# A change to a kernel

A Trainium2 kernel in raw Bass. Each change is traced through the code before it is run; then its result is given, and at the end why.

## The inputs

From the reference program:

~~~python
D_MODEL = 1024
BATCH = 1
SEQ = 512
DEPTH = 2
CTX_LEN = 256
GRID_W = 64
EPS = 1e-6
ROPE_BASE = 10000.0
Q_BLOCK = 128
f32 = jnp.float32
H_A = 4
DH_A = 64
DV_A = 2 * DH_A
A_W = H_A * DV_A
H_B = 4
DH_B = 128
B_W = H_B * DH_B
GDN_CHUNK = 64
CONV_K = 5
H_C = 8
DH_C = 128
WIN_R = 8
WIN_C = 16
MIX_ODD = H_C * DH_C
MIX_EVEN = A_W + B_W
EVEN_IN = 3 * A_W + 4 * B_W + 4 * H_B
EVEN_CUTS = [A_W, 2 * A_W, 3 * A_W, 3 * A_W + 3 * B_W, 3 * A_W + 4 * B_W]
FF_HIDDEN = ((8 * D_MODEL // 3 + 255) // 256) * 256
N_EVEN = (DEPTH + 1) // 2
N_ODD = DEPTH // 2
N_MIXERS = 3
PLE_DIM = 256
D_FF = 4 * D_MODEL
RMS_EPS = 1e-6
SC_WIDTH = 3
ATTN_HEAD_DIM = 128
ATTN_HEADS_PER_GROUP = D_MODEL // ATTN_HEAD_DIM
DILATED_PATTERNS = ((128, 1), (512, 4), (2048, 16))
N_ATTN_GROUPS = len(DILATED_PATTERNS)
ROPE_THETA = 500000.0
ROPE_DIM = ATTN_HEAD_DIM // 4
D_RNN = 1280
N_LRU_BLOCKS = 10
LRU_BLOCK = D_RNN // N_LRU_BLOCKS
LRU_CONV_WIDTH = 4
LRU_C = 8.0
_drawn_inputs = setup_inputs
def setup_inputs(seed=0):
    out = dict(first_inputs(seed))
    for name, value in second_inputs(seed + 1).items():
        if name != "x":
            out[name + "_2"] = value
    return out
def setup_inputs(seed=0):
    import zlib
    import numpy as np
    out = dict(_drawn_inputs(seed))
    spreads = {}
    factors = {'norm_mix': 7.424,
     'norm_ffn': 4.554,
     'diff_qk_gain': 8.0,
     'diff_lambda': 8.0,
     'diff_subln': 52.936,
     'gdn_norm': 8.0,
     'na_qk_gain': 8.0,
     'na_rpb': 64.0,
     'norm_ple_2': 200.0,
     'norm_mix_2': 7.492,
     'norm_mlp_2': 33.485,
     'p_2': 8.0,
     'attn_w_qkv_2': 3.185,
     'attn_w_o_2': 3.198,
     'ple_w_gate_2': 8.0,
     'ple_w_proj_2': 8.0}
    for name, (base, spread) in spreads.items():
        noise = np.random.default_rng([zlib.crc32(name.encode()), seed]).standard_normal(out[name].shape)
        drawn = base * np.exp(spread * noise) if base else spread * noise
        out[name] = __import__('jax').numpy.asarray(drawn.astype(out[name].dtype))
    for name, factor in factors.items():
        out[name] = (out[name] * factor).astype(out[name].dtype)
    return out
~~~

## The kernel

This version passes the check below. Parts that the changes do not touch are left out, as marked.

~~~python
from contextlib import ExitStack
import numpy as np
import concourse.bass as bass
from concourse import mybir
P = 128
D = 1024
KD = D // P
LAT, CTX = 512, 256
T = LAT + CTX
NT = T // P
HD = 128
FF = 2816
# ... lines 13 to 15 left out
GRID = 64
H_EVEN, H_ODD = 4, 8
# ... lines 18 to 23 left out
QUARTER = [(slice(0, 32), slice(32, 64)), (slice(96, 128), slice(64, 96))]
CORNER = [(slice(64, 128), slice(0, 64)), (slice(0, 64), slice(64, 128))]
BIGM = 1.0e30
LN_EPS = 1e-6
# ... lines 28 to 35 stand in the diff
ACT = mybir.ActivationFunctionType
AX = mybir.AxisListType.X
ds = bass.ds
def shape_constants():
    c = {}
    p = np.arange(P)
    c["ident"] = np.eye(P)
    c["ones"] = np.ones((P, P))
    c["sel32"] = (p[:, None] % 32 == np.arange(34)[None]) * 1.0
    c["half"] = (p[:, None] // 64 == p[None, :] // 64) * 1.0
    r = np.zeros((P, P))
    e = np.arange(0, P, 2)
    r[e + 1, e] = -1.0
# ... lines 49 to 58 stand in the diff
    ok4 = p[None, :] <= p[:, None]
    ok16 = ok4 & ((p[:, None] - p[None, :]) % 4 == 0)
    c["dil"] = np.concatenate([np.where(ok4, 0.0, -BIGM), np.where(ok16, 0.0, -BIGM)], 1)
    inv = np.float32(10000.0) ** (-np.arange(16, dtype=np.float32) / np.float32(16))
    t = np.arange(LAT)
    row, col = (t // GRID).astype(np.float32), (t % GRID).astype(np.float32)
    ang = np.concatenate([row[:, None] * inv, col[:, None] * inv], 1)
# ... lines 66 to 83 left out
    for name, width in parts:
# ... lines 85 to 94 left out
CONST_AT, CONST_N = offsets(CONST_PARTS)
COL_AT, COL_N = offsets(COL_PARTS)
# ... lines 97 to 103 left out
FILLS, BUFS, _f, _b = {}, {}, 0, 0
for _name, _nf, _nb in LINEAR:
    FILLS[_name], BUFS[_name] = _f, _b
# ... lines 107 to 128 left out
def views(nc, ctx):
# ... lines 130 to 134 left out
    big = sb("arena", BIG)
    const, cols = sb("const", CONST_N), sb("cols", COL_N)
    sq, rs = sb("square", 2 * T), sb("rstd", 2 * T)
    small = sb("small", SMALL)
    psl = ctx.enter_context(nc.psum_tensor("ps_lin", [P, 2, 1024], F32))
    psc = ctx.enter_context(nc.psum_tensor("ps_c", [P, 1024], F32))
    psd = ctx.enter_context(nc.psum_tensor("ps_d", [P, 1024], F32))
    def cut(t, at, *dims):
        n = int(np.prod(dims))
        v = t[:, at:at + n]
        if len(dims) == 2:
            v = v.rearrange("p (a b) -> p a b", a=dims[0])
        if len(dims) == 3:
            v = v.rearrange("p (a b c) -> p a b c", a=dims[0], b=dims[1])
        return v
# ... lines 150 to 226 left out
    for name, width in (("down0", T), ("down1", LAT)):
        m["DOWN"][name] = (m["HID"], width, m["STR"]["up" + name[-1]],
                           pair_sums(m["HID"], width, lambda p: (h, 1152 * p) if p < 5 else (big, 16896 + 1152 * (p - 5))))
    for name in ("mdown0", "mdown1"):
        m["DOWN"][name] = (m["HIDM"], LAT, mlp,
# ... lines 232 to 238 stand in the diff
    m["FS"], m["CT"], m["RS2"] = cut(big, 0, 6, LAT), cut(big, 3072, 2, LAT), cut(big, 9216, LAT)
    m["DQ"], m["DR"] = cut(big, 22528, 2, LAT), cut(big, 3072, 6, LAT)
    m["DV"], m["WV0"] = cut(big, 6144, 3, LAT), cut(big, 0, KD, P)
    m["DPT"] = cut(big, 7680, NT, P)
    m["DSB"] = cut(big, 8448, 4, T)
    m["DC"], m["DS"], m["DT"] = cut(big, 11520, LAT), cut(big, 12032, LAT), cut(big, 12544, 4, LAT)
    m["band"] = cut(big, 14592, (2 * NRES - 1) * P)
# ... lines 246 to 252 stand in the diff
SUMS = KD - 2
GATE_PIECES = KD + 2
MM_COUNT = {n: KD + i for i, n in enumerate(NORMS)}
ACC_COUNT = {n: SUMS * i for i, n in enumerate(NORMS)}
# ... lines 257 to 267 left out
class Chain:
    def __init__(self, eng, sem):
        self.eng, self.sem, self.n, self.steps = eng, sem, 0, 0
# ... lines 271 to 275 left out
    def loop(self, count, per, body, first=0):
        start = self.n
        with self.eng.Fori(first, count) as i:
            self.n, before = start + (i - first) * per, self.steps
            body(i)
            assert self.steps - before == per, (self.steps - before, per)
        self.n = start + (count - first) * per
def parts(width):
    return [(0, LAT)] + ([(LAT, width)] if width > LAT else [])
def network(nc, a):
    with ExitStack() as ctx:
        m = views(nc, ctx)
        s = Sems(nc, ctx)
        X, H, O, psl, psc, psd = (m[k] for k in ("X", "H", "O", "psl", "psc", "psd"))
        ident, ones, WC, WR = m["ident"], m["ones"], m["WC"], m["WR"]
        def whole(ps):
            return [(ps[:, u:v], u, v) for u, v in parts(T)]
        SIDE = whole(psd)
        CYB, YCYB = ([v[:, u:u + 512] for u in (0, 512)] for v in (psl[:, 0, :], psl[:, 1, :]))
        def four(v, g):
# ... lines 296 to 305 left out
        def made(n, i, first=False):
# ... lines 307 to 309 left out
        def _(sp):
            def load(dst, src, sem):
                sp.dma_start(dst, src).then_inc(sem, 16)
# ... lines 313 to 320 left out
            for i, sem in enumerate(mod_in):
                load(m["W0"][:, i, :].rearrange("p (k n) -> p k n", k=KD), first_mod[:, :, i * LAT:(i + 1) * LAT], sem)
# ... lines 323 to 343 left out
            def all_done(name):
                n = [x[0] for x in LINEAR].index(name)
                nxt = LINEAR[n + 1][0] if n + 1 < len(LINEAR) else "end"
                def f(sl):
                    if sl == 0:
                        sp.wait_ge(buf_full[0], BUFS[nxt])
                        sp.wait_ge(buf_full[1], BUFS[nxt])
                return f
            def half_done(name):
                n = [x[0] for x in LINEAR].index(name)
                nxt = LINEAR[n + 1][0]
                def f(sl):
                    sp.wait_ge(buf_full[1], BUFS[nxt] - 1 + sl)
# ... lines 357 to 383 left out
            for h in range(H_EVEN):
                n = MOD_STEPS * h
                mod_fill(n + 1)
                if h + 1 < H_EVEN:
                    sp.wait_ge(buf_full[1], BUFS["even_b"] + 2 * h + 1)
# ... lines 389 to 391 left out
                if h + 1 < H_EVEN:
                    sp.wait_ge(buf_full[0], BUFS["even_b"] + 2 * h + 2)
# ... lines 394 to 455 left out
            down_over("down0")
            for k in range(0, KD, 4):
# ... lines 458 to 466 stand in the diff
                if h >= 2:
                    sp.wait_ge(s.a_lin, 2 * h - 2)
                fill_pair(ow, h % 2, [h * P, 1024 + h * P])
            sp.wait_ge(s.a_lin, 2 * H_ODD - 2)
            for k in range(0, KD, 4):
                load(WC[0][:, k:k + 4, :], ow.rearrange("(k p) n -> p k n", p=P)[:, k:k + 4, 3072 - 2 * P:3072], s.v1_in)
# ... lines 473 to 538 left out
            for k in range(KD):
                sp.wait_ge(s.h_new, H_COUNT["final"] - KD + k + 1)
                sp.dma_start(a["out"][:, k, :], H[:, k, 0:LAT]).then_inc(s.stored, 16)
            sp.wait_ge(s.stored, 16 * KD)
        @block.tensor
        def _(pe):
            mm = pe.matmul
            def steps(out, pairs):
                for j, (lhs, rhs) in enumerate(pairs):
                    last = mm(out, lhs, rhs, start=(j == 0), stop=(j == len(pairs) - 1))
                return last
            def product(par, c, pairs, width, norm_of=None, conv=False, between=None):
                if not isinstance(c, int) or c > 0:
                    pe.wait_ge(buf_free[par], c)
                for j, (lhs, rhs) in enumerate(pairs):
                    if norm_of in LATE and j == KD - 1:
                        square_sum(norm_of, width)
                    if norm_of:
                        pe.wait_ge(s.h_new, H_COUNT[norm_of] - KD + j + 1)
# ... lines 558 to 565 left out
            def begun(name, n, k0, k1, width):
                if k0 == 0:
                    pe.wait_ge(ring_full[0], 32 * (FILLS[name] + 1))
                    pe.wait_ge(buf_free[n], BUFS[name])
# ... lines 570 to 575 left out
            def cols_phase(name, iters, width, src=H, norm_of=None, conv=False, ahead=0):
                f, b = FILLS[name], BUFS[name]
                def two(i, first):
                    for sl in range(2):
                        pe.wait_ge(ring_full[sl], 32 * (f + i + 1))
                        for n in range(2):
# ... lines 582 to 585 left out
                            product(n, b + 2 * i + sl, [(WC[sl][:, k, n * P:(n + 1) * P], src[:, k, :])
                                                        for k in range(KD)], width,
                                    norm_of=norm_of if head else None, conv=conv and head)
# ... lines 589 to 648 left out
            def strassen(name, width, of, over=True, between=None, own=None):
                inputs_first = of not in LATE
                st, base, ev, half = STRASSEN[name]
                sums, weights, _ = m["STR"][name]
# ... lines 653 to 656 left out
                for q in range(2):
                    pe.wait_ge(buf_free[q], BUFS[name])
# ... lines 659 to 747 left out
                    pe.wait_ge(s.mod_out, n - 1)
                modulate(psl[:, n % 2, 0:LAT], m["W0"][:, n, :].rearrange("p (k n) -> p k n", k=KD))
            pe.wait_ge(s.mod_turn, 4)
            gather(m["ROWS0"])
            cols_phase("even_qk", 2, T, norm_of="mix0")
            def values(b, weights, f=None, norm_of=None, behind_first=None, width=LAT):
                for t in range(NT):
                    pe.wait_ge(buf_free[t % 2], b + t // 2)
                    for k in range(KD):
                        if f is not None and t == 0 and k % 4 == 0:
                            pe.wait_ge(ring_full[k // 4], 32 * (f + 1))
                        if norm_of and t == 0:
                            pe.wait_ge(s.h_new, H_COUNT[norm_of] - KD + k + 1)
                        last = mm(psl[:, t % 2, 0:width], H[:, k, t * P:(t + 1) * P], weights[:, k, :],
                                  start=(k == 0), stop=(k == KD - 1))
                    last.then_inc(buf_full[t % 2], 1)
                    if t == 0 and behind_first is not None:
                        behind_first()
            pe.wait_ge(s.wg_in, 16)
            for u, v in parts(T):
                for k in range(KD):
                    j = k % 4
                    last = mm(psd[32 * j:32 * j + 32, u:v], m["WG"][:, k, :], H[:, k, u:v], start=(k < 4), stop=(k >= 4))
# ... lines 771 to 783 left out
            for q in range(2):
                pe.wait_ge(buf_free[q], BUFS["even_b"])
            pe.wait_ge(s.g_ready, 6)
            PR, PT = m["PR"], m["PT"]
# ... lines 788 to 801 left out
            with pe.Fori(0, H_EVEN) as h:
# ... lines 803 to 811 left out
                for j, (q, ps) in enumerate([("QN", psc[:, 0:LAT]), ("KN", psc[:, LAT:2 * LAT])]):
                    pe.wait_ge(s.d_norm, 2 * h + j + 1)
                    mm(ps, m["rotA"], m[q][:, 0:LAT], start=True, stop=True).then_inc(s.d_rot, 1)
# ... lines 815 to 865 left out
            for q in range(2):
                pe.wait_ge(buf_free[q], BUFS["even_out"])
# ... lines 868 to 1027 left out
            cols_phase("even_out", 2, T, O, ahead=1)
            square_sum("ffn0", T)
            strassen("up0", T, "ffn0")
            pe.wait_ge(s.up_new, KF)
            down_phase("down0")
            square_sum("mix1", T)
            values(BUFS["odd_v"], m["WV"], FILLS["odd_v"], norm_of="mix1")
            pe.wait_ge(s.v1_in, 32)
            values(BUFS["odd_v"] + 3, m["WV1"], width=2 * P)
            NPT, SB = m["NPT"], m["SB"]
            def raw_q(h, out):
                pe.wait_ge(ring_full[h % 2], 32 * (FILLS["near_qk"] + h // 2 + 1))
                steps(out, [(WC[h % 2][:, k, 0:P], H[:, k, 0:LAT]) for k in range(KD)]).then_inc(s.a_lin, 1)
            def raw_k(h, k0, k1):
                for k in range(k0, k1):
                    for u, v in parts(T):
                        last = mm(psd[:, u:v], WC[h % 2][:, k, P:2 * P], H[:, k, u:v], start=(k == 0), stop=(k == KD - 1))
                if k1 == KD:
                    last.then_inc(s.a_lin, 1)
            def late_values(h, t0, t1):
                if t0 == 0:
                    pe.wait_ge(s.v1_in, 64)
                    pe.wait_ge(s.a_ln, 2 * H_ODD)
                    pe.wait_ge(s.a_raw, H_ODD + h + 2)
                c = (h - (H_ODD - 2)) * P
                for t in range(t0, t1):
                    last = steps(psd[:, t * P:(t + 1) * P],
                                 [(H[:, k, t * P:(t + 1) * P], WC[0][:, k, c:c + P]) for k in range(KD)])
                last.then_inc(s.a_lin, 1)
            def mean_square(h, j, out):
                w = (T, LAT)[j]
                pe.wait_ge(s.a_sq, 2 * h + 2 - j)
                for u, v in parts(w):
                    last = mm(out[:, u:v], ones, m["SQ"][:, 1 - j, u:v], start=True, stop=True)
                last.then_inc(s.a_ms, 1)
            def scores(g):
                h, i = g // 4, g % 4
                if i == 0:
# ... lines 1066 to 1089 stand in the diff
            raw_q(1, psc[:, 0:LAT])
            for q in range(2):
                pe.wait_ge(buf_free[q], BUFS["odd_out"])
                mean_square(0, q, psl[:, q, :])
            pe.wait_ge(s.a_raw, 2)
            raw_k(1, 0, 6)
            scores(0)
            raw_k(1, 6, KD)
            scores(1)
            for h in range(H_ODD):
# ... lines 1100 to 1106 stand in the diff
                turn(g)
                scores(g + 3)
                if h + 1 < H_ODD:
# ... lines 1110 to 1118 left out
                if h + 2 < H_ODD:
                    pe.wait_ge(s.a_ln, 2 * h + 4)
                    pe.wait_ge(s.a_raw, 2 * h + 5)
# ... lines 1122 to 1127 left out
                if h + 1 < H_ODD:
                    scores(g + 5)
                if h + 2 < H_ODD:
# ... lines 1131 to 1138 stand in the diff
            strassen("up1", LAT, "ffn1")
            pe.wait_ge(s.up_new, 2 * KF)
            down_phase("down1")
# ... lines 1142 to 1164 left out
            DV, DR, DSB, DPT = m["DV"], m["DR"], m["DSB"], m["DPT"]
            def dil_scores(h, i):
                ps = [psc, psd][i % 2]
# ... lines 1168 to 1285 left out
        def flat(v):
            return v.rearrange("p a b -> p (a b)")
        def by_residue(v):
            return v.rearrange("p (q r) -> p r q", r=NRES)
        def tiles(v):
            return v.rearrange("p (t c) -> p t c", c=P)
# ... lines 1292 to 1297 left out
        def over_tiles(mat, n=NT):
            return mat.unsqueeze(1).to_broadcast([P, n, mat.shape[1]])
        MOD, SQ, RS = m["MOD"], m["SQ"], m["RS"]
        @block.scalar
        def _(act):
# ... lines 1303 to 1313 left out
            def rstd(todo, scale, ready, sem):
# ... lines 1315 to 1317 left out
                for dst, src, count in todo:
                    fn(dst, dst, ACT.Exp, scale=-0.5).then_inc(sem, 1)
# ... lines 1320 to 1332 left out
            def product_copies(name, c):
# ... lines 1334 to 1338 left out
                for i in range(2):
                    act.wait_ge(s.u_m, 7 * n + i + 1)
                    fn(m["DOWN"][name][2][2][i], m["PROD"][2 + i][:, 0:hw], ACT.Copy).then_inc(s.u_copy, 1)
            def square_of(name, width, k):
                if name in DOWN_NORM:
                    act.wait_ge(s.x_down, KD * list(DOWN_NORM).index(name) + k + 1)
                elif name in AFTER:
                    act.wait_ge(buf_free[k % 2], BUFS[AFTER[name]] + k // 2 + 1)
# ... lines 1347 to 1353 left out
                fn(SQ[:, k % 2, 0:width], X[:, k, 0:width], ACT.Square).then_inc(s.n_sq, 1)
            def rstd_of_norm(name, width):
                logs()
                act.wait_ge(s.n_mm, MM_COUNT[name])
                r = RS[:, 0, 0:width]
                chain(fn(r, psc[:, 0:width], ACT.Ln, bias=m["eps"], scale=1.0 / D))
                fn(r, r, ACT.Exp, scale=-1.0 if name in ("mlp2", "mlp3") else -0.5).then_inc(s.n_rs, 1)
            def shifts(name, width):
                if name in MODS:
                    l, w = MODS[name]
# ... lines 1364 to 1371 stand in the diff
            for q in range(2):
                fn(m["SC"][:, :, q], m["v_c"][:, q * KD:(q + 1) * KD], ACT.Silu).then_inc(s.cc_ready, 1)
# ... lines 1374 to 1379 left out
            fn(m["GR"], psd[:, 0:T], ACT.Copy).then_inc(s.g_act, 1)
            def even_values(t):
                act.wait_ge(buf_full[0], BUFS["even_v"] + t // 2 + 1)
                fn(m["V"][:, t, :], psl[:, 0, 0:LAT], ACT.Copy).then_inc(buf_free[0], 1)
# ... lines 1384 to 1388 left out
            fn(m["e_la"], m["e_la"], ACT.Ln, bias=1.0).then_inc(s.g_act, 1)
            fn(m["nalog"], m["rows"][:, 256:264], ACT.Exp).then_inc(s.g_act, 1)
            act.wait_ge(s.g_ready, 2)
            fn(m["lam"][:, 0:2], m["lam"][:, 0:2], ACT.Exp).then_inc(s.g_act, 1)
            for t in (2, 4):
                even_values(t)
            PR, PT, Z, NM = m["PR"], m["PT"], m["Z"], m["NM"]
            bb = BUFS["even_b"]
            def later(h, sl):
                act.wait_ge(buf_full[0], bb + 2 * h + sl + 1)
                fn(flat(m["FB"])[:, ds((4 * h + 2 * sl) * T, T)], psl[:, 0, 0:T], ACT.Copy).then_inc(buf_free[0], 1)
            def mod_rows(h, j):
                act.wait_ge(s.mod_mm, 4 + MOD_STEPS * h + j + 1)
                act.wait_ge(s.mod_turn, 4 + MOD_STEPS * h + max(j - 2, 0))
                fn(m["AT"][j % 3], psd[:, LAT:2 * LAT], ACT.Copy).then_inc(s.mod_out, 1)
            def diff_head(h):
                for j in range(2):
                    fn(SQ[:, j, :], flat(m["F"])[:, ds((4 * j + h) * T, T)], ACT.Square).then_inc(s.d_sq, 1)
# ... lines 1407 to 1411 left out
                def exps(i):
                    u0 = 0 if i < 4 else LAT
                    for mp in range(2):
                        act.wait_ge(s.d_max, 12 * h + 2 * i + mp + 1)
                        fn(PR[2 * (i % 2) + mp][:, u0:T], psl[:, mp, u0:T], ACT.Exp, scale=0.125,
                           bias=NM[:, 2 * (i % 2) + mp:2 * (i % 2) + mp + 1],
# ... lines 1418 to 1420 left out
                for i in range(NT):
# ... lines 1422 to 1426 left out
                    if i < 4:
                        fn(PT[:, :, i * P:(i + 1) * P], tiles(psc[:, 0:T]), ACT.Copy).then_inc(s.d_pt, 1)
# ... lines 1429 to 1438 left out
            act.wait_ge(buf_free[1], BUFS["even_b"])
            chain.loop(H_EVEN, 3, diff_head)
            gS, gD = m["gS"], m["gD"]
            def gate_of(h):
                act.wait_ge(s.r_kq, h + 1)
                act.wait_ge(s.r_sq, 2 * h + 2)
                fn(m["gk"][h % 2], flat(m["FB"])[:, (12 + h) * T:(13 + h) * T], ACT.Silu).then_inc(s.r_gate, 1)
# ... lines 1446 to 1462 left out
            def rstd_of_head(n):
                for j in range(2):
                    act.wait_ge(s.r_ln, 2 * n + j + 1)
                    fn(RS[:, j, :], RS[:, j, :], ACT.Exp, scale=-0.5).then_inc(s.r_rs, 1)
            def exp_gate(n):
                act.wait_ge(s.r_gh, n + 1)
                fn(m["eg"][n % 2], m["gh"][n % 2], ACT.Exp).then_inc(s.r_eg, 1)
# ... lines 1470 to 1474 left out
            def exp_decay(n, d):
                act.wait_ge(s.r_diff, 2 * n + d + 1)
                fn(gD[:, d * NT:(d + 1) * NT, :], gD[:, d * NT:(d + 1) * NT, :], ACT.Exp).then_inc(s.r_decay, 1)
# ... lines 1478 to 1488 left out
            def out_rstd(h):
                act.wait_ge(s.r_oln, h + 1)
                fn(RS[:, 0, :], RS[:, 0, :], ACT.Exp, scale=-0.5).then_inc(s.r_ors, 1)
            def delta_head(h):
# ... lines 1493 to 1497 left out
                fn(half(m["bv"], 1), tiles(psl[:, 0, 0:T]), ACT.Copy).then_inc(s.r_vt_out, 1)
# ... lines 1499 to 1501 left out
                fn(m["kt"], tiles(psl[:, 1, 0:T]), ACT.Copy).then_inc(s.r_kt_out, 1)
                if h:
                    out_rstd(h - 1)
                for e in range(1, LEVELS):
                    for g in range(3 if e < LAST else 2):
                        c = 3 * (e - 1) + g
                        act.wait_ge(s.r_cy, R_CY * h + c + 1)
                        if e < LAST:
                            fn(four(gS, g), tiles(CYB[c % 2]), ACT.Copy).then_inc(s.r_cy_out, 1)
                        else:
                            lo, up = CORNER[g]
                            fn(half(gS, g)[up, :, lo], corners(CYB[c % 2][up, :]), ACT.Copy).then_inc(s.r_cy_out, 1)
                    if e == LAST:
                        for d in range(2):
# ... lines 1516 to 1518 left out
                            fn(half(m["gY"], d)[up, :, lo], corners(YCYB[c % 2][up, :]), ACT.Copy).then_inc(s.r_corner, 1)
# ... lines 1520 to 1539 left out
                for d in range(2):
                    act.wait_ge(s.r_w, 2 * h + d + 1)
                    fn(half(m["nwT"], d), tiles(psl[:, d, 0:T]), ACT.Copy).then_inc(s.r_w_out, 1)
                if n is not None:
                    exp_decay(n, 1)
                for i in range(NT):
                    for d in range(2):
                        act.wait_ge(s.r_u, 12 * h + 2 * i + d + 1)
                        fn(m["gu"][:, d, :], psc[:, d * 512:d * 512 + P], ACT.Copy).then_inc(s.r_u_out, 1)
            act.wait_ge(buf_free[1], BUFS["even_out"])
# ... lines 1550 to 1570 left out
            def strassen(name, width, then=None, loop=True):
# ... lines 1572 to 1575 left out
                def slot(i, sl):
# ... lines 1577 to 1581 left out
                    fn(c3, m3, ACT.Copy).then_inc(s.u_copy, 1)
                    act.wait_ge(s.u_m, made(n, 4, first))
                    fn(c4, m4, ACT.Copy).then_inc(s.u_copy, 1)
# ... lines 1585 to 1604 left out
            norm("mix1", T)
            for r in range(2):
                for t in (0, 2, 4):
# ... lines 1608 to 1619 stand in the diff
                if h:
                    act.wait_ge(s.a_ms, 2 * h - j)
                fn(SQ[:, j, 0:w], (m["FQ"], m["FK"])[j][:, h % 2, :], ACT.Square).then_inc(s.a_sq, 1)
            def rstd_of(h, j, ps):
# ... lines 1624 to 1626 left out
                r = RS[:, j, 0:(LAT, T)[j]]
                fn(r, ps, ACT.Ln, bias=m["eps"], scale=1.0 / P).then_inc(s.a_ln, 1)
                act.wait_ge(s.a_ln, 2 * h + 2 - j)
# ... lines 1630 to 1646 stand in the diff
            square(0, 1)
            raw(1, 0, psc[:, 0:LAT])
            for q in range(2):
# ... lines 1650 to 1685 left out
            def mlp(l):
# ... lines 1687 to 1689 left out
                def projected(c, ps):
                    act.wait_ge(s.ple_m, KD * l + c + 1)
                    fn(m["PJ"][:, c, :], ps, ACT.Copy).then_inc(s.ple_out, 1)
# ... lines 1693 to 1737 left out
            def turned(h, i):
# ... lines 1739 to 1741 left out
                fn(m["DPT"], tiles(psc[:, 0:T]), ACT.Copy).then_inc(s.l_pt, 1)
            def output(h):
                act.wait_ge(s.l_pv, 4 * h + 4)
                fn(by_residue(flat(O)[:, ds(h * T, LAT)]),
                   psd[:, 0:LAT].rearrange("p (r q) -> p r q", r=NRES), ACT.Copy).then_inc(s.l_o, 1)
            _, base, ev, _ = STRASSEN["dil"]
            def dil_copies(h, g, first):
# ... lines 1749 to 1751 left out
                for i in range(2):
                    fn(m["STR"]["dil"][2][i], m["PRODQ"][2 + i], ACT.Copy).then_inc(s.u_copy, 1)
# ... lines 1754 to 1780 left out
        def _(dve):
            tt, ts, stt = dve.tensor_tensor, dve.tensor_scalar, dve.scalar_tensor_tensor
            mul, add, sub = ALU.mult, ALU.add, ALU.subtract
            chain = Chain(dve, s.dve_step)
            Z, NM, MX, RZ, PR = m["Z"], m["NM"], m["MX"], m["RZ"], m["PR"]
            def copies(name, iters, dst, width):
                b = BUFS[name]
                with dve.Fori(0, iters) as i:
                    for sl in range(2):
                        dve.wait_ge(buf_full[1], b + 2 * i + sl + 1)
                        dve.tensor_copy(flat(dst)[:, ds((4 * i + 2 * sl + 1) * width, width)],
                                        psl[:, 1, 0:width]).then_inc(buf_free[1], 1)
            def norm(name, width, gains, strassen=None):
                n = NORMS.index(name)
                if strassen is not None:
                    weight_sums(strassen, 0, 0)
# ... lines 1797 to 1803 stand in the diff
                        input_differences(strassen, name, width, j)
                    input_sums(strassen, width)
                    weight_sums(strassen, 0, 1)
            def blocks_of_input(j, hw, width):
                return H[:, 2 * j, 0:hw], H[:, 2 * j, hw:width], H[:, 2 * j + 1, 0:hw], H[:, 2 * j + 1, hw:width]
# ... lines 1809 to 1838 left out
            def hidden_sums(name, pairs):
                src, width, _, sums = m["DOWN"][name]
# ... lines 1841 to 2105 left out
            def differences(n, d, places):
# ... lines 2107 to 2111 left out
                stt(half(gD, d), half(gD, d), -1.0, half(gD, d), mul, ALU.min).then_inc(s.r_diff, 1)
            def head_out(h):
# ... lines 2114 to 2117 left out
                tt(flat(O)[:, (4 + h) * T:(5 + h) * T], gv, m["gk"][h % 2], mul).then_inc(s.o_new, 1)
            def by_pair(v):
                return v.rearrange("p (a b) c -> p a b c", a=2)
            def level(e, g):
                rows = m["levels"][:, e, :, :] if g == 1 else m["levels"][:, e, g // 2:g // 2 + 1, :]
                return rows.unsqueeze(2).to_broadcast([P, 2, 2, P])
            def delta_head(h):
# ... lines 2125 to 2139 left out
                for d in range(2):
                    tt(half(m["aqk"], d), tiles(psd[:, 0:T]), half(gD, d), mul).then_inc(s.r_kq_out, 1)
# ... lines 2142 to 2174 left out
                for i in range(NT):
# ... lines 2176 to 2188 left out
                    for d in range(2):
                        t = TILES[d][i]
                        dve.wait_ge(s.r_oT, c + d + 1)
                        o, src = gv[:, t * P:(t + 1) * P], psl[:, d, 512:512 + P]
                        if t in seen:
                            dve.wait_ge(s.r_o, c + d)
                            tt(o, o, src, add).then_inc(s.r_o, 1)
                        else:
                            dve.tensor_copy(o, src).then_inc(s.r_o, 1)
# ... lines 2198 to 2229 left out
            for r in range(2):
                for t in (1, 3, 5):
                    dve.wait_ge(buf_full[1], BUFS["odd_v"] + 3 * r + t // 2 + 1)
                    w = LAT if r == 0 else 2 * P
                    dve.tensor_copy(m["VO"][:, t, r * LAT:r * LAT + w], psl[:, 1, 0:w]).then_inc(buf_free[1], 1)
            dve.wait_ge(s.rb_in, 16 * H_ODD)
            SB, BM, DSB = m["SB"], m["BM"], m["DSB"]
            def normalise(h):
                for j, (q, f) in ((1, ("NKN", "FK")), (0, ("NQN", "FQ"))):
# ... lines 2239 to 2261 stand in the diff
            scale(0)
            for g in range(4 * H_ODD):
# ... lines 2264 to 2272 left out
            def next_input(g):
                return lambda k: ts(H[:, k, 0:LAT], X[:, k, 0:LAT], g(0, k), None, mul).then_inc(s.h_new, 1)
# ... lines 2275 to 2283 left out
            def angles():
# ... lines 2285 to 2298 left out
                ts(DT[:, 2, :], DT[:, 2, :], -pi, pi, ALU.max, ALU.min).then_inc(s.angle, 1)
            def scaled_gate(i, x, y):
                tt(m["GT"][:, i, x:y], m["GT"][:, i, x:y], RS[:, 0, x:y], mul).then_inc(s.ple_rs, 1)
# ... lines 2302 to 2339 left out
            def mlp(l):
# ... lines 2341 to 2344 left out
                def squares(i, sl):
                    dve.wait_ge(s.u_out, 2 * (ev + 2 * i + sl) + 2)
                    for v in tiles_of(i, sl):
                        stt(v, v, 0.0, v, ALU.max, mul).then_inc(s.hid_new, 1)
# ... lines 2349 to 2382 left out
            def conv(k):
# ... lines 2384 to 2392 left out
                tt(O[:, k, 0:LAT], c, gate, mul).then_inc(s.o_conv, 1)
# ... lines 2394 to 2421 left out
            def dil_head(h, first=False):
# ... lines 2423 to 2457 left out
                def maxes(i):
                    ps = [psc, psd][i % 2]
# ... lines 2460 to 2490 left out
        def _(pool):
# ... lines 2492 to 2528 left out
            pool.wait_ge(buf_free[0], BUFS["even_b"])
            pool.wait_ge(buf_free[1], BUFS["even_b"])
            head_values(0)
            def round_(h):
                head_values(h)
                for q in range(2):
                    pool.wait_ge(buf_free[q], BUFS["even_b"] + 2 * h)
# ... lines 2536 to 2539 left out
            def eye(h):
                for d in range(2):
# ... lines 2542 to 2545 left out
                    pool.tensor_copy(half(m["gX"], d), over_tiles(ident)).then_inc(s.r_eye, 1)
# ... lines 2547 to 2565 left out
            for h in range(H_EVEN):
# ... lines 2567 to 2593 left out
                for d in range(2):
                    tt(half(qg, d), half(qg, d), tiles(m["gq"][h % 2]), mul).then_inc(s.r_ops, 1)
# ... lines 2596 to 2599 left out
            def hidden_sums(name):
                st, base, _, groups = DOWN[name]
                src, width, _, sums = m["DOWN"][name]
# ... lines 2603 to 2613 left out
            def dil_weight_sums(h, g):
# ... lines 2615 to 2617 left out
                pool.wait_ge(ring_full[g % 2], 32 * (FILLS["dil"] + 2 * h + g // 2 + 1))
# ... lines 2619 to 2642 left out
def kernel(**inputs):
# ... lines 2644 to 2646 left out
    def chunked(v):
        return np.ascontiguousarray(v).reshape(-1, P).T
    cols = {"norm_mix": f["norm_mix"], "norm_ffn": f["norm_ffn"], "ada_b": f["ada_b"],
            "subln": f["diff_subln"], "conv": f["gdn_conv"], "gdn_norm": f["gdn_norm"],
            "na_gain": f["na_qk_gain"], "norm_mix_2": f["norm_mix_2"], "norm_mlp_2": f["norm_mlp_2"],
            "norm_ple_2": f["norm_ple_2"], "norm_final_2": f["norm_final_2"], "sconv": f["sc_w_conv_2"]}
    cols = {k: chunked(v) for k, v in cols.items()}
# ... lines 2654 to 2663 stand in the diff
    turned = np.r_[0:16, 32:48, 16:32, 48:HD]
    qkv = np.concatenate([qkv[:, :48][:, :, turned], qkv[:, 48:]], 1).reshape(D, 72 * HD)
    consts = shape_constants()
    arrays = {
        "const": np.concatenate([consts[k] for k, _ in CONST_PARTS], 1),
        "cols": np.ascontiguousarray(np.concatenate([cols[k] for k, _ in COL_PARTS], 1)),
        "rows": np.ascontiguousarray(np.broadcast_to(rows, (P, rows.size))),
# ... lines 2671 to 2688 left out
~~~

## The check

Each version is built for the chip and then run in the instruction-level simulator with its race detector on. The run must end, and the outputs must be finite and agree with the reference within bounds. A version can fail by a data race, a semaphore race, a deadlock, NaN or inf, wrong values, a read of memory that it has not written, or a refusal by the build. The simulator fills memory that was never written with NaN and refuses most reads of bytes that still belong to an earlier tile.

## Change 1, to the kernel above

~~~diff
--- before.py
+++ after.py
@@ -28,8 +28,7 @@
 LAM_INIT = 0.2
 NRES = 4
 RPB_R, RPB_C = 15, 31
-RPB_PAD = 64
-BW = 14 * GRID
+BLOCKS = [(0, 1), (1, 2), (2, 3), (0, 3)]
 F32 = mybir.dt.float32
 I32 = mybir.dt.int32
 ALU = mybir.AluOpType
@@ -49,10 +48,9 @@
     r[e, e + 1] = 1.0
     c["rotA"] = r
     c["upto"] = np.stack([p[:, None] <= p[None, :], p[:, None] >= p[None, :]], 1) * 1.0
-    cols = np.arange(GRID)
-    start = np.clip(cols - 8, 0, GRID - 16)
-    ok = (cols[None] >= start[:, None]) & (cols[None] < start[:, None] + 16)
-    c["near"] = np.tile(np.where(ok, 0.0, -BIGM), (2, 1))
+    i, j = (p % 16)[:, None], np.arange(32)[None]
+    ok = np.concatenate([(j >= i) & (j < i + 16), (i >= 8) == (j < 16)], 1)
+    c["near"] = np.where(ok, 0.0, -BIGM)
     x = np.add.outer(np.arange(2 * NRES - 1) - 3, NRES * p).ravel()[None]
     ok = (x <= 4 * p[:, None]) & (x >= 4 * p[:, None] - 128)
     c["band"] = np.where(ok, 0.0, -BIGM)
@@ -232,7 +230,7 @@
                            pair_sums(m["HIDM"], LAT, lambda p: (o, 768 * p) if p < 8 else (h, 768 * (p - 8))))
     m["WV"], m["WV1"] = cut(ring, 0, KD, LAT), cut(big, 0, KD, 2 * P)
     m["FQ"], m["FK"], m["VO"] = cut(big, 0, 2, LAT), cut(big, 1024, 2, T), cut(big, 10240, NT, D)
-    m["BM"] = cut(big, 16384, H_ODD, 14, GRID)
+    m["BM"] = cut(big, 16384, H_ODD, 4, P)
     m["NQN"] = [cut(big, 23552, LAT), cut(big, 2560, LAT)]
     m["NKN"] = [cut(big, 24064, T), cut(big, 3072, T)]
     m["SB"], m["NPT"] = cut(big, 3840, 4, T), cut(big, 6912, NT, LAT)
@@ -246,7 +244,6 @@
     return m
 BIG = 25600
 SMALL = 952
-RBW = 3784
 AFTER = {"ffn0": "even_out", "ffn1": "odd_out", "mlp2": "sc_out", "mlp3": "dil_out"}
 AFTER_PLE = {"mix3": 0, "final": 1}
 H_COUNT = {n: KD * (i + 1) for i, n in enumerate(NORMS)}
@@ -458,9 +455,7 @@
                 load(m["WV1"][:, k:k + 4, :],
                      ow.rearrange("(k p) n -> p k n", p=P)[:, k:k + 4, 2048 + LAT:2048 + LAT + 2 * P], s.v1_in)
             for h in range(H_ODD):
-                rows = bass.AP(tensor=a["rpb"].tensor, offset=h * RPB_R * RPB_C,
-                               ap=[[RBW, P], [RPB_C, 14], [1, GRID]])
-                load(m["BM"][:, h, :, :], rows, s.rb_in)
+                load(m["BM"][:, h, :, :], a["rpb"][:, h, :, :], s.rb_in)
             for q in range(2):
                 sp.wait_ge(buf_full[q], BUFS["odd_v"] + 3)
             for h in range(H_ODD):
@@ -1066,24 +1061,34 @@
                     pe.wait_ge(s.a_norm, 2 * h + 2)
                 if g >= 2:
                     pe.wait_ge(s.a_s_out, g - 1)
-                for u, v in parts(T):
-                    last = mm(psl[:, g % 2, u:v], m["NQN"][h % 2][:, i * P:(i + 1) * P], m["NKN"][h % 2][:, u:v],
-                              start=True, stop=True)
+                query = m["NQN"][h % 2][:, i * P:(i + 1) * P]
+                keys = m["NKN"][h % 2].rearrange("p (t c) -> p t c", c=P)
+                b0, b1 = BLOCKS[i]
+                if i == 2:
+                    last = mm(psl[:, g % 2, 0:LAT], query, keys[:, b0:NT, :], start=True, stop=True)
+                else:
+                    mm(psl[:, g % 2, 0:256], query, keys[:, b0:b1 + 1:b1 - b0, :], start=True, stop=True)
+                    last = mm(psl[:, g % 2, 256:LAT], query, keys[:, 4:NT, :], start=True, stop=True)
                 last.then_inc(s.a_s, 1)
             def turn(g):
                 pe.wait_ge(s.a_p, g + 1)
                 pe.wait_ge(s.a_pt, g)
-                if g % 4 == 0:
-                    pe.wait_ge(s.a_o, g // 4)
-                for b in range(NT):
+                for b in range(4):
                     last = pe.transpose(psc[:, b * P:(b + 1) * P], SB[:, g % 4, b * P:(b + 1) * P], ident)
                 last.then_inc(s.a_turn, 1)
-            def attend(h):
-                pe.wait_ge(s.a_pt, 4 * h + 4)
-                if h >= H_ODD - 2:
-                    pe.wait_ge(s.a_raw, H_ODD + h + 3)
-                steps(psc[:, 0:LAT], [(m["VO"][:, b, h * P:(h + 1) * P], NPT[:, b, :]) for b in range(NT)])\
-                    .then_inc(s.a_pv, 1)
+            def attend(h, i0, i1):
+                if i0 == 0:
+                    pe.wait_ge(s.a_o, h)
+                    if h >= H_ODD - 2:
+                        pe.wait_ge(s.a_raw, H_ODD + h + 3)
+                for i in range(i0, i1):
+                    pe.wait_ge(s.a_pt, 4 * h + i + 1)
+                    query = slice(i * P, (i + 1) * P)
+                    last = steps(psc[:, LAT + i * P:LAT + (i + 1) * P],
+                                 [(m["VO"][:, b, h * P:(h + 1) * P], NPT[:, j, query])
+                                  for j, b in enumerate(BLOCKS[i] + (4, 5))])
+                if i1 == 4:
+                    last.then_inc(s.a_pv, 1)
             raw_q(0, psc[:, 0:LAT])
             raw_k(0, 0, KD)
             pe.wait_ge(s.a_raw, 1)
@@ -1100,7 +1105,7 @@
                 g = 4 * h
                 scores(g + 2)
                 if h:
-                    attend(h - 1)
+                    attend(h - 1, 0, 4)
                 if h + 1 < H_ODD:
                     pe.wait_ge(s.a_raw, 2 * h + 4)
                     mean_square(h + 1, 0, psd)
@@ -1131,8 +1136,10 @@
                     raw_k(h + 2, 5, KD)
                 if h == H_ODD - 2:
                     late_values(h, 3, 6)
+                if h == H_ODD - 1:
+                    attend(h, 0, 2)
                 turn(g + 3)
-            attend(H_ODD - 1)
+            attend(H_ODD - 1, 2, 4)
             pe.wait_ge(s.a_o, H_ODD)
             cols_phase("odd_out", 2, LAT, O)
             square_sum("ffn1", LAT)
@@ -1364,8 +1371,11 @@
                     for k in range(KD):
                         act.wait_ge(s.n_scaled, KD * list(MODS).index(name) + k + 1)
                         for q, (u, v) in enumerate(parts(width)):
-                            last = fn(H[:, k, u:v], H[:, k, u:v], ACT.Identity,
-                                      bias=MOD[:, l * 48 + 24 * w + k, q:q + 1])
+                            out, src = H[:, k, u:v], (O if name == "mix1" else H)[:, k, u:v]
+                            if name == "mix1" and q == 0:
+                                out = out.rearrange("p (b r c) -> p r b c", b=4, r=8)
+                                src = src.rearrange("p (r b c) -> p r b c", r=8, b=4)
+                            last = fn(out, src, ACT.Identity, bias=MOD[:, l * 48 + 24 * w + k, q:q + 1])
                         last.then_inc(s.h_new, 1)
             act.wait_ge(s.cols_in, 16)
             act.wait_ge(s.cleared, 3)
@@ -1608,12 +1618,26 @@
                     act.wait_ge(buf_full[0], BUFS["odd_v"] + 3 * r + t // 2 + 1)
                     w = LAT if r == 0 else 2 * P
                     fn(m["VO"][:, t, r * LAT:r * LAT + w], psl[:, 0, 0:w], ACT.Copy).then_inc(buf_free[0], 1)
+            def halves_of_queries(v):
+                v = v.rearrange("p (a r e c) -> p a r e c", a=4, r=8, e=2)
+                return v[:, :, :, 0, :], v[:, 0:3, :, 1, :], v[:, 3, :, 1, :]
+            def halves_of_blocks(v):
+                v = v.rearrange("p (b r e c) -> p b r e c", b=4, r=8, e=2)
+                return v[:, :, :, 1, :], v[:, 1:4, :, 0, :], v[:, 0, :, 0, :]
+            def halves_of_rows(v):
+                v = v.rearrange("p (r b e c) -> p b r e c", r=8, b=4, e=2)
+                return v[:, :, :, 1, :], v[:, 1:4, :, 0, :], v[:, 0, :, 0, :]
             def raw(h, j, ps):
                 act.wait_ge(s.a_lin, 2 * h + j + 1)
                 if h >= 2:
                     act.wait_ge(s.a_norm, 2 * h - 2)
                 dst = (m["FQ"], m["FK"])[j][:, h % 2, :]
-                fn(dst, ps, ACT.Copy).then_inc(s.a_raw, 1)
+                if j == 0:
+                    for out, src in zip(halves_of_queries(dst), halves_of_blocks(ps)):
+                        last = fn(out, src, ACT.Copy)
+                else:
+                    last = fn(dst, ps, ACT.Copy)
+                last.then_inc(s.a_raw, 1)
             def square(h, j):
                 w = (LAT, T)[j]
                 act.wait_ge(s.a_raw, 2 * h + j + 1)
@@ -1630,17 +1654,20 @@
                 fn(r, r, ACT.Exp, scale=-0.5).then_inc(s.a_rs, 1)
             def exps(g):
                 act.wait_ge(s.a_max, g + 1)
-                fn(m["SB"][:, g % 4, :], m["SB"][:, g % 4, :], ACT.Exp, bias=NM[:, g % 4:g % 4 + 1],
+                fn(m["SB"][:, g % 4, 0:LAT], m["SB"][:, g % 4, 0:LAT], ACT.Exp, bias=NM[:, g % 4:g % 4 + 1],
                    accum_out=Z[:, g % 4:g % 4 + 1]).then_inc(s.a_exp, 1)
             def turned(g):
                 act.wait_ge(s.a_turn, g + 1)
-                fn(m["NPT"][:, :, g % 4 * P:(g % 4 + 1) * P], tiles(psc[:, 0:T]), ACT.Copy).then_inc(s.a_pt, 1)
+                fn(m["NPT"][:, 0:4, g % 4 * P:(g % 4 + 1) * P], tiles(psc[:, 0:LAT]), ACT.Copy).then_inc(s.a_pt, 1)
             def late_values(h):
                 act.wait_ge(s.a_lin, 2 * h + 6)
                 fn(m["VO"][:, :, h * P:(h + 1) * P], tiles(psd[:, 0:T]), ACT.Copy).then_inc(s.a_raw, 1)
             def head_out(h):
                 act.wait_ge(s.a_pv, h + 1)
-                fn(flat(O)[:, h * T:h * T + LAT], psc[:, 0:LAT], ACT.Copy).then_inc(s.a_o, 1)
+                outs = halves_of_rows(flat(O)[:, h * T:h * T + LAT])
+                for out, src in zip(outs, halves_of_queries(psc[:, LAT:2 * LAT])):
+                    last = fn(out, src, ACT.Copy)
+                last.then_inc(s.a_o, 1)
             raw(0, 0, psc[:, 0:LAT])
             square(0, 0)
             raw(0, 1, psd[:, 0:T])
@@ -1797,7 +1824,8 @@
                 dve.wait_ge(s.n_rs, n + 1)
                 for k in range(KD):
                     for q, (u, v) in enumerate(parts(width)):
-                        last = stt(H[:, k, u:v], X[:, k, u:v], gains(q, k), RS[:, 0, u:v], mul, mul)
+                        out = O if name == "mix1" else H
+                        last = stt(out[:, k, u:v], X[:, k, u:v], gains(q, k), RS[:, 0, u:v], mul, mul)
                     last.then_inc(s.n_scaled if name in MODS else s.h_new, 1)
                 if strassen is not None:
                     for j in range(KD // 2):
@@ -2239,23 +2267,25 @@
                     dve.wait_ge(s.a_rs, 2 * h + 2 - j)
                     stt(m[q][h % 2], m[f][:, h % 2, :], m["v_na_gain"][:, j:j + 1], RS[:, j, 0:(LAT, T)[j]],
                         mul, mul).then_inc(s.a_norm, 1)
-                chain(tt(BM[:, h, :, :], BM[:, h, :, :], over_tiles(m["near"], 14), add))
+                rows = BM[:, h, :, :].rearrange("p b (r c) -> p b r c", r=8)
+                near = m["near"].rearrange("p (b c) -> p b c", b=4).unsqueeze(2).to_broadcast([P, 4, 8, 16])
+                chain(tt(rows, rows, near, add))
             def maxes(g):
-                h, r0, z = g // 4, 2 * (g % 4), g % 4
+                h, z = g // 4, g % 4
                 dve.wait_ge(s.a_s, g + 1)
                 if g >= 4:
                     dve.wait_ge(s.a_turn, g - 3)
-                row = BM[:, h, 6 - r0:6 - r0 + LAT // GRID, :].rearrange("p a b -> p (a b)")
-                stt(SB[:, z, 0:LAT], psl[:, g % 2, 0:LAT], HD ** -0.5, row, mul, add).then_inc(s.a_biased, 1)
-                ts(SB[:, z, LAT:T], psl[:, g % 2, LAT:T], HD ** -0.5, None, mul).then_inc(s.a_s_out, 1)
+                row = flat(BM[:, h, 0:2, :] if z < 3 else BM[:, h, 2:4, :])
+                stt(SB[:, z, 0:256], psl[:, g % 2, 0:256], HD ** -0.5, row, mul, add).then_inc(s.a_biased, 1)
+                ts(SB[:, z, 256:LAT], psl[:, g % 2, 256:LAT], HD ** -0.5, None, mul).then_inc(s.a_s_out, 1)
                 dve.wait_ge(s.a_biased, g + 1)
                 dve.wait_ge(s.a_s_out, g + 1)
-                chain(dve.reduce_max(MX[:, z:z + 1], SB[:, z, :], AX))
+                chain(dve.reduce_max(MX[:, z:z + 1], SB[:, z, 0:LAT], AX))
                 ts(NM[:, z:z + 1], MX[:, z:z + 1], -1.0, None, mul).then_inc(s.a_max, 1)
             def scale(g):
                 dve.wait_ge(s.a_exp, g + 1)
                 softmax_scale(g, g % 4, 1)
-                ts(SB[:, g % 4, :], SB[:, g % 4, :], RZ[:, g % 4:g % 4 + 1], None, mul).then_inc(s.a_p, 1)
+                ts(SB[:, g % 4, 0:LAT], SB[:, g % 4, 0:LAT], RZ[:, g % 4:g % 4 + 1], None, mul).then_inc(s.a_p, 1)
             normalise(0)
             maxes(0)
             maxes(1)
@@ -2654,10 +2684,11 @@
     cols["c"] = np.concatenate([chunked(f["c"]), chunked(f["c_ctx"])], 1)
     cols["diff_gain"] = np.concatenate([f["diff_qk_gain"][0]] * 2, 1).T
     rows = np.concatenate([f["diff_lambda"].ravel(), f["gdn_a_log"].ravel(), f["gdn_dt_bias"].ravel()])
-    flat = np.pad(f["na_rpb"].ravel(), RPB_PAD)
-    first = [RPB_PAD + 15 + RPB_C * (1 - p // GRID) - p % GRID for p in range(P)]
-    wide = np.pad(flat, (0, 128))
-    rpb = np.stack([wide[q:q + RBW] for q in first])
+    q, k = np.arange(P)[:, None], np.arange(P)[None]
+    rows_apart, cols_apart = k // 16 - q // 16 + 7, k % 16 - q % 16
+    table = f["na_rpb"].reshape(H_ODD, RPB_R, RPB_C)
+    rpb = np.stack([table[:, rows_apart, np.clip(cols_apart + d, 0, RPB_C - 1)] for d in (7, 23, 23, 7)], 1)
+    rpb = np.ascontiguousarray(rpb.transpose(2, 0, 1, 3))
     def features(t):
         return np.ascontiguousarray(t.T.reshape(-1, P, t.shape[0]).transpose(1, 0, 2))
     qkv = f["attn_w_qkv_2"][0].reshape(D, 72, HD)
~~~

### Trace

**Step 1, the hunks in order.**
- Constants: `RPB_PAD` and `BW` go, and `BLOCKS` names two key blocks for each query tile.
- `near`: still 128 by 64, with new contents.
- `m["BM"]`: 14x64 per head becomes 4x128, at arena 16384.
- `RBW` goes, and the `rpb` load becomes a plain slice (`rb_in`).
- `scores`: writes 512 columns of `psl` instead of 768.
- `turn`: four transposes in `psc[0:512]`, with the `a_o` wait removed.
- `attend`: per tile, into `psc[512:1024]`, with a new `a_o` wait, and split for the last head.
- `shifts`/`norm` for `mix1`: DVE writes `O`, and ACT writes a permuted `H`.
- `raw`: the query copy is split in three. `exps` and `turned` are narrowed. `head_out` becomes three copies from `psc[512:1024]`.
- `normalise`, `maxes`, `scale`: narrowed, with new bias views.
- Host: a new `rpb` table.

**Step 2, do the blocks cover the window?** The removed mask started at clip(col-8, 0, 48) and was 16 wide. Query columns 8+16a+i, for a=0..2, have start 16a+i, so their keys lie in blocks a and a+1. Local key j satisfies i <= j < i+16, which is the new first mask half. Columns 0..7 see keys 0..15 (block 0). Columns 56..63 see keys 48..63 (block 3). `BLOCKS[3] = (0, 3)` matches. All eight rows fall inside the window, as before.

**Step 3, the permutation of keys and queries.** In `shifts`, the source `(r b c)` with r=8, b=4 gives c=16, so token 64r+16b+c goes to 128b+16r+c. Both views are [P,8,4,16]. The queries come from `raw`:
- Tile a, e=0 takes block a, e=1: columns 16a+8 to 16a+15.
- Tiles 0..2, e=1 take blocks 1..3, e=0.
- Tile 3, e=1 takes block 0, e=0: columns 0..7.

In tile 3, i<8 is therefore columns 56..63, and i>=8 is columns 0..7. The mask `(i >= 8) == (j < 16)` gives i>=8 the first block (0) and i<8 the second (3). That is correct.

**Step 4, the way back.** `head_out` zips `halves_of_rows` with `halves_of_queries`. Tile a, e=0 goes to block a, e=1. Tiles 0..2, e=1 go to blocks 1..3, e=0. Tile 3, e=1 goes to block 0, e=0. Shapes are [P,4,8,8], [P,3,8,8] and [P,8,8] on both sides, and every one of the 512 columns is written once. `O` is in raster order again, matching `X` at `odd_out`.

**Step 5, the bias table.** The old index was row kr-qr+7 and column kc-qc+15. The new columns are:
- Tile a, first block: kk-(8+i)+15 = kk-i+7.
- Tile a, second block: kk-i+23.
- Tile 3, block 0, qc=i-8: kk-i+23.
- Tile 3, block 3, qc=56+i, kc=48+kk: kk-i+7.

This is `(7, 23, 23, 7)`. Only masked pairs can be clipped: a live pair such as kk=15, i=8 gives 30, which is in range. The stack is [8,4,128,128], and the transpose makes it [128,8,4,128]. `maxes` takes pair 0:2 for z<3 and 2:4 for z=3. The mask view [P,4,8,16] repeats 16 columns over the rows, which agrees with key order `(r c)`. A view with three free dimensions already appears in `level`. The load still adds 16 eight times, as `16 * H_ODD` requires. The new `BM` ends at 16384+4096=20480, below `NQN` at 23552. The declaration of `a["rpb"]` is left out.

**Step 6, `scores`.** The slices are i=0 `0:2:1`, i=1 `1:3:1` and i=3 `0:4:3` (blocks 0 and 3). i=2 takes blocks 2,3,4,5 in one 512-column product. Each output lies in one bank. The second `start=True` in the bank clears bits and not data, as the Trainium skill's PSUM page states, and no group there is still accumulating. Slot g%2 is reused after `a_s_out` reaches g-1, which is raised by the later of the two DVE reads of g-2. The queue is FIFO. The moving view is [P,2,128] against an output [P,256]. The element counts agree, but no printed line shows how the builder compares ranks, so this stays a small doubt.

**Step 7, does dropping the `a_o` wait from `turn` open a collision?** `psc` is 1024 fp32, so two banks. Transposes now use only columns 0..511, and `attend` only 512..1023. ACT reads one bank for `a_pt` and the other for `a_o`. `turn(g)` waits `a_pt >= g`, which frees its own bank. `turn(0)` follows the wait `a_raw >= 4`, past the copy of `raw_q(1)`. `attend(h)` waits `a_o >= h`, so head h-1 has left the upper bank. Lines 1110 to 1118 and 1122 to 1127 are left out, so any use of `psc` there cannot be checked.

**Step 8, `attend` contents.** For head 3, tile 1, the wait is `a_pt >= 14`, the blocks are 1,2,4,5, and `NPT[:, 0..3, 128:256]` pairs with them in score order. `VO` tile b comes from permuted `H`, so it holds the same tokens. The four groups share a bank one after another, each closed before the next clears bits. `turned(4h)` overwrites `NPT` only after `turn(4h)`, issued behind `attend(h-1)` on a PE whose matmuls complete in order.

**Step 9, can the split last head hang?** In the h=7 trip, `attend(7, 0, 2)` waits `a_o >= 7`, `a_raw >= 18`, and `a_pt` 29 then 30. The old `turn(28)` already required `a_o >= 7`, so ACT issues `head_out(6)` before `turned(28)`. The transposes for 28 and 29 precede this point. `a_raw` 18 is the copy of `late_values(7)`. If ACT placed it after `turned(31)`, there would be a cycle, but ACT lines 1650 to 1685 are left out and nothing printed shows that order. `attend(7, 2, 4)` then waits 31 and 32, reads tiles not touched earlier, and raises `a_pv` to 8.

**Step 10, `O` as scratch for `mix1`.** DVE writes `O` after `n_rs`, which needs the square sum that PE issues behind `down_phase("down0")`. The squares themselves wait on `x_down`. The earlier `even_out` reads of `O` and the `down0` reads are thus finished. ACT waits `n_scaled` for each k, then reads `O`, context part included, since DVE writes both parts. PE waits `h_new` before reading `H`. The first `head_out` comes later on the same ACT queue and behind PE products of that `H`. `O` has stride T per chunk, so 512:768 exists.

**Step 11, partial ranges and increments.** `SB[:, z, 0:LAT]` is fully written as 0:256 and 256:512 before `reduce_max`, and exp, scale and the four transposes read only that range. In `raw`, `last.then_inc` stands on the final copy of a strict FIFO engine, as `shifts` does for its two parts, and raises `a_raw` once. `NPT` slots 4 and 5 are never read. The bias `stt` has one PSUM input.

**Step 12, weighing.** The geometry, mask, bias and block order agree by hand, and the semaphore totals are unchanged. The riskiest new access is `turn` without `a_o` beside `head_out`. It is closed by `psc[:, LAT + i * P:LAT + (i + 1) * P]`, in the other bank. What remains is the ACT order of the late values, left-out uses of `psc`, and the rank of the matmul views. The forecast is that the version passes.

Verdict before the run: it passes the check (chance of passing: 80 in 100).

### Result

The version passed the check. It also gave the right result on a Trainium2 chip.

## Why change 1 passed

A near version was refused by the build:

~~~text
AssertionError: matmul: the stationary operand (lhsT) lowers to [[6144, 128], [64, 8], [1, 16]], which must be a [K, M] pattern with exactly one free dimension (got 3 dims including the partition dim); slice or rearrange lhsT so its free dims merge (the compiler back end: "RHS AP can only have one free dimension")
  line 2717, in kernel: network(nc, aps)
  line 540, in network: @block.tensor
  line 1035, in _: values(BUFS["odd_v"], m["WV"], FILLS["odd_v"], norm_of="mix1", tokens=block_tokens)
  line 762, in values: last = mm(psl[:, t % 2, 0:width], tokens(k, t), weights[:, k, :],
~~~

From that version to this one (the hunks that bear on the fault; 6 others are left out):

~~~diff
--- before.py
+++ after.py
@@ -286,6 +286,4 @@
         X, H, O, psl, psc, psd = (m[k] for k in ("X", "H", "O", "psl", "psc", "psd"))
         ident, ones, WC, WR = m["ident"], m["ones"], m["WC"], m["WR"]
-        def by_block(v):
-            return v.rearrange("p (r b c) -> p b r c", r=8, b=4)
         def whole(ps):
             return [(ps[:, u:v], u, v) for u, v in parts(T)]
@@ -748,9 +746,5 @@
             gather(m["ROWS0"])
             cols_phase("even_qk", 2, T, norm_of="mix0")
-            def block_tokens(k, t):
-                return by_block(H[:, k, 0:LAT])[:, t] if t < 4 else H[:, k, t * P:(t + 1) * P]
-            def row_tokens(k, t):
-                return H[:, k, t * P:(t + 1) * P]
-            def values(b, weights, f=None, norm_of=None, behind_first=None, width=LAT, tokens=row_tokens):
+            def values(b, weights, f=None, norm_of=None, behind_first=None, width=LAT):
                 for t in range(NT):
                     pe.wait_ge(buf_free[t % 2], b + t // 2)
@@ -760,5 +754,5 @@
                         if norm_of and t == 0:
                             pe.wait_ge(s.h_new, H_COUNT[norm_of] - KD + k + 1)
-                        last = mm(psl[:, t % 2, 0:width], tokens(k, t), weights[:, k, :],
+                        last = mm(psl[:, t % 2, 0:width], H[:, k, t * P:(t + 1) * P], weights[:, k, :],
                                   start=(k == 0), stop=(k == KD - 1))
                     last.then_inc(buf_full[t % 2], 1)
@@ -1033,7 +1027,7 @@
             down_phase("down0")
             square_sum("mix1", T)
-            values(BUFS["odd_v"], m["WV"], FILLS["odd_v"], norm_of="mix1", tokens=block_tokens)
+            values(BUFS["odd_v"], m["WV"], FILLS["odd_v"], norm_of="mix1")
             pe.wait_ge(s.v1_in, 32)
-            values(BUFS["odd_v"] + 3, m["WV1"], width=2 * P, tokens=block_tokens)
+            values(BUFS["odd_v"] + 3, m["WV1"], width=2 * P)
             NPT, SB = m["NPT"], m["SB"]
             def raw_q(h, out):
@@ -1054,5 +1048,5 @@
                 for t in range(t0, t1):
                     last = steps(psd[:, t * P:(t + 1) * P],
-                                 [(block_tokens(k, t), WC[0][:, k, c:c + P]) for k in range(KD)])
+                                 [(H[:, k, t * P:(t + 1) * P], WC[0][:, k, c:c + P]) for k in range(KD)])
                 last.then_inc(s.a_lin, 1)
             def mean_square(h, j, out):
@@ -1377,6 +1372,9 @@
                         act.wait_ge(s.n_scaled, KD * list(MODS).index(name) + k + 1)
                         for q, (u, v) in enumerate(parts(width)):
-                            last = fn(H[:, k, u:v], H[:, k, u:v], ACT.Identity,
-                                      bias=MOD[:, l * 48 + 24 * w + k, q:q + 1])
+                            out, src = H[:, k, u:v], (O if name == "mix1" else H)[:, k, u:v]
+                            if name == "mix1" and q == 0:
+                                out = out.rearrange("p (b r c) -> p r b c", b=4, r=8)
+                                src = src.rearrange("p (r b c) -> p r b c", r=8, b=4)
+                            last = fn(out, src, ACT.Identity, bias=MOD[:, l * 48 + 24 * w + k, q:q + 1])
                         last.then_inc(s.h_new, 1)
             act.wait_ge(s.cols_in, 16)
@@ -1826,5 +1825,6 @@
                 for k in range(KD):
                     for q, (u, v) in enumerate(parts(width)):
-                        last = stt(H[:, k, u:v], X[:, k, u:v], gains(q, k), RS[:, 0, u:v], mul, mul)
+                        out = O if name == "mix1" else H
+                        last = stt(out[:, k, u:v], X[:, k, u:v], gains(q, k), RS[:, 0, u:v], mul, mul)
                     last.then_inc(s.n_scaled if name in MODS else s.h_new, 1)
                 if strassen is not None:
~~~

The change could most easily have broken where key tiles follow 16-column blocks and not rows. `VO` must hold its tokens in the order of `NPT`, and `H` is the stationary operand of `values` and `late_values`.

The near version kept `H` in raster order and took `by_block(H[:, k, 0:LAT])[:, t]` as lhsT. A block is 8 rows of 16 columns at step 64, so it lowered to `[[6144, 128], [64, 8], [1, 16]]`, and the build refused it. The deciding rule comes from the message: lhsT must have exactly one free dimension.

This version permutes once, while `H` is made. ACT writes `out.rearrange("p (b r c) -> p r b c", b=4, r=8)`, so token 64r+16b+c lands at 128b+16r+c. `H[:, k, t * P:(t + 1) * P]` is then both block t and one run of 128.

The permutation is not done in place. For `mix1`, DVE writes `O`, and ACT reads `O` after `n_scaled`. Permuting `H` onto itself would overwrite tokens still to be read (not run).

Moving operands may keep two free dimensions: `keys[:, b0:b1 + 1:b1 - b0, :]` built and ran. `BLOCKS`, the mask `(i >= 8) == (j < 16)`, the table offsets `(7, 23, 23, 7)` and the `halves_of_*` views all agree on one order.

The trace in hindsight. The forecast was right. Steps 2 to 5 decided it: they show that the key order, query order, mask and bias offsets agree. Step 8 adds that `VO` and `NPT` pair in the same order. 

The trace never asked whether the stationary operand is one run, which is the point where the near version failed. Step 6 doubted only the moving operand's rank; the pass settles that. Step 12 named the `psc` bank split as the riskiest access, which is sound but not what the near run tests.

Steps 7 and 9 left open the unseen uses of `psc` and the ACT order around the late values. The pass shows no race or deadlock there under the simulator, and the chip run gave the right result.

To carry over. When a change reorders tokens that also feed matmuls, write out the lowered pattern of every stationary operand and check that it has exactly one free dimension. Then check that mask, bias, keys and values share the new order, and that the reordering copy does not write over its own source.
